# A change to a kernel

A Trainium2 kernel in raw Bass. Each change is traced through the code before it is run; then its result is given, and at the end why.

## The inputs

From the reference program:

~~~python
D_MODEL = 1024
BATCH = 1
SEQ = 256
DEPTH = 2
DEC_BATCH = 1
DEC_SEQ = 512
PAST_LEN = 128
GRID_W = 64
HEAD_DIM = 64
AXIAL_DIM = HEAD_DIM // 2
GQA_HEADS = 8
GQA_KV_HEADS = 2
GQA_GROUP = GQA_HEADS // GQA_KV_HEADS
DIFF_HEADS = 4
DIFF_V_DIM = 2 * HEAD_DIM
GQA_Q = GQA_HEADS * HEAD_DIM
GQA_KV = GQA_KV_HEADS * HEAD_DIM
DIFF_QK = DIFF_HEADS * 2 * HEAD_DIM
DIFF_V = DIFF_HEADS * DIFF_V_DIM
MIX_WIDTH = GQA_Q + DIFF_V
IN_WIDTH = GQA_Q + 2 * GQA_KV + 2 * DIFF_QK + DIFF_V
SPLITS = (GQA_Q, GQA_Q + GQA_KV, GQA_Q + 2 * GQA_KV, GQA_Q + 2 * GQA_KV + DIFF_QK, GQA_Q + 2 * GQA_KV + 2 * DIFF_QK)
D_FF = ((8 * D_MODEL + 3 * 256 - 1) // (3 * 256)) * 256
ROPE_THETA = 10000.0
Q_BLOCK = 128
NORM_EPS = 1e-6
DIFF_NORM_EPS = 1e-5
kernel_name = "hybrid_gqa_axial_diffattn_encoder"
_drawn_inputs = setup_inputs
def setup_inputs(seed: int = 0) -> dict:
    key = jax.random.key(seed)
    ks = jax.random.split(key, 18)
    f32 = jnp.float32
    def gain(k, shape):
        return 1.0 + 0.02 * jax.random.normal(k, shape, f32)
    return {
        "x_prompt": jax.random.normal(ks[0], (BATCH, SEQ, D_MODEL), f32),
        "x_sample": jax.random.normal(ks[1], (DEC_BATCH, DEC_SEQ, D_MODEL), f32),
        "w_in": jax.random.normal(ks[2], (DEPTH, D_MODEL, IN_WIDTH), f32) * D_MODEL ** -0.5,
        "w_out": jax.random.normal(ks[3], (DEPTH, MIX_WIDTH, D_MODEL), f32) * MIX_WIDTH ** -0.5,
        "attn_norm": gain(ks[4], (DEPTH, D_MODEL)),
        "gqa_q_norm": gain(ks[5], (DEPTH, HEAD_DIM)),
        "gqa_k_norm": gain(ks[6], (DEPTH, HEAD_DIM)),
        "diff_lambda_q1": 0.1 * jax.random.normal(ks[7], (DEPTH, HEAD_DIM), f32),
        "diff_lambda_k1": 0.1 * jax.random.normal(ks[8], (DEPTH, HEAD_DIM), f32),
        "diff_lambda_q2": 0.1 * jax.random.normal(ks[9], (DEPTH, HEAD_DIM), f32),
        "diff_lambda_k2": 0.1 * jax.random.normal(ks[10], (DEPTH, HEAD_DIM), f32),
        "diff_sub_norm": gain(ks[11], (DEPTH, DIFF_V_DIM)),
        "ffn_norm": gain(ks[12], (DEPTH, D_MODEL)),
        "w_gate_up": jax.random.normal(ks[13], (DEPTH, D_MODEL, 2 * D_FF), f32) * D_MODEL ** -0.5,
        "w_down": jax.random.normal(ks[14], (DEPTH, D_FF, D_MODEL), f32) * D_FF ** -0.5,
        "final_norm": gain(ks[15], (D_MODEL,)),
    }
def setup_inputs(seed=0):
    import zlib
    import numpy as np
    out = dict(_drawn_inputs(seed))
    spreads = {}
    factors = {'gqa_q_norm': 8.0,
     'gqa_k_norm': 8.0,
     'diff_lambda_q2': 4.136,
     'diff_sub_norm': 3.656,
     'ffn_norm': 3.2,
     'final_norm': 2.842}
    for name, (base, spread) in spreads.items():
        noise = np.random.default_rng([zlib.crc32(name.encode()), seed]).standard_normal(out[name].shape)
        drawn = base * np.exp(spread * noise) if base else spread * noise
        out[name] = __import__('jax').numpy.asarray(drawn.astype(out[name].dtype))
    for name, factor in factors.items():
        out[name] = (out[name] * factor).astype(out[name].dtype)
    return out
~~~

## The kernel

This version passes the check below. Parts that the changes do not touch are left out, as marked.

~~~python
import concourse.bass as bass
from concourse import mybir
from contextlib import ExitStack
# ... lines 4 to 9 stand in the diff
P = 128
D = 1024
KT = D // P
T_PROMPT, T_SAMPLE = 2, 4
T = T_PROMPT + T_SAMPLE
TOK = T * P
HALF_TOK = TOK // 2
L = 2
HD = 64
GQA_Q, GQA_KV, DIFF_QK, DIFF_V = 512, 128, 512, 512
FF = 2816
FT = FF // P
EPS, SUB_EPS = 1e-6, 1e-5
# ... lines 23 to 38 stand in the diff
          diff_sub_norm, gains, w_gate_up, w_down, ident_c, rope_c, laminit_c, y_prompt, y_sample):
    ctx = ExitStack()
    with ctx:
        def sb(name, shape, dt=F32, where=ctx):
            return where.enter_context(nc.sbuf_tensor(name, shape, dt))
        class Signal:
            def __init__(self, name, per, credit=0):
                self.sem = ctx.enter_context(nc.semaphore(name))
                self.per, self.credit = per, credit
            def at(self, l, k):
                return l * self.per + (self.credit + 1 + k)
        x = sb("x", [P, T, D])
        hT_hi = sb("hT_hi", [P, KT, TOK], F32R)
        hT_lo = sb("hT_lo", [P, KT, TOK], F32R)
        w_raw = [sb(f"w_raw{s}", [P, 1024]) for s in range(RAW)]
        w_hi = [sb(f"w_hi{s}", [P, 1024], F32R) for s in range(SPLIT)]
        w_lo = [sb(f"w_lo{s}", [P, 1024], F32R) for s in range(SPLIT)]
# ... lines 56 to 62 stand in the diff
        rope_g = sb("rope_g", [P, 4, 4, HD])
        qk_gain = sb("qk_gain", [P, 2, L, HD])
        lam_in = stage[:, 5, :].rearrange("p (i l d) -> p i l d", i=4, l=L)
        lam_prod = stage[:, 4, 0:2 * L * HD].rearrange("p (s l d) -> p s l d", s=2, l=L)
# ... lines 67 to 75 stand in the diff
        ss = sb("ss", [P, 1])
# ... lines 77 to 83 left out
        sub_eps = sb("sub_eps", [P, 1])
# ... lines 85 to 98 stand in the diff
            k_lo = sb("k_lo", [P, TOK], F32R, attn)
            mix = sb("mix", [P, T, P], F32, attn)
        with ExitStack() as ffn:
# ... lines 102 to 107 stand in the diff
        BANK_PT, BANK_O, BANK_M = 4, 6, 7
# ... lines 109 to 112 left out
        w_hi_done = Signal("w_hi_done", CHUNKS)
        w_lo_done = Signal("w_lo_done", CHUNKS, credit=RAW)
        w_used = Signal("w_used", CHUNKS - 2 * FT - 13, credit=1)
        setup = Signal("setup", 0)
        half_set = Signal("half_set", 0)
# ... lines 118 to 128 left out
        headsq_done = Signal("headsq_done", 2 * T)
        hss_done = Signal("hss_done", 2 * T)
# ... lines 131 to 134 left out
        rope_t_done = Signal("rope_t_done", 4 * T)
# ... lines 136 to 159 stand in the diff
        out_done = Signal("out_done", 2 * T)
        gate_done = Signal("gate_done", FT)
        up_done = Signal("up_done", FT)
# ... lines 163 to 170 left out
        for g, (_, _, k, _) in enumerate(PROJ):
# ... lines 172 to 192 left out
        def spread(ap, axis, n):
            shape = list(ap.shape)
            return ap.unsqueeze(axis).broadcast_to(shape[:axis] + [n] + shape[axis:])
        def one(ap):
# ... lines 197 to 202 stand in the diff
        wdn = w_down.rearrange("l (k p) c -> l p k c", p=P)
        @block.sync
        def _(sp):
# ... lines 206 to 245 left out
        def _(pool):
# ... lines 247 to 252 left out
            for i, src in enumerate((gqa_q_norm, gqa_k_norm)):
                pool.dma_start(qk_gain[:, i, :, :].rearrange("p l d -> p (l d)"),
                               row(src.rearrange("l d -> (l d)"))).then_inc(const_loaded.sem, 16)
            for i, src in enumerate((lq1, lk1, lq2, lk2)):
                pool.dma_start(lam_in[:, i, :, :].rearrange("p l d -> p (l d)"),
                               row(src.rearrange("l d -> (l d)"))).then_inc(const_loaded.sem, 16)
            pool.dma_start(sub_all[:, :, :].rearrange("p l d -> p (l d)"),
# ... lines 260 to 266 stand in the diff
                pool.wait_ge(sums_ready.sem, sums_ready.at(l, e))
# ... lines 268 to 270 left out
            def norm(l, m):
                for t in range(T):
# ... lines 273 to 279 stand in the diff
                pool.dma_start(gain[:, :], row(gains[at(l * 2 + 1), :].rearrange("o c -> (o c)"))).then_inc(gain_loaded.sem, 16)
                for g in range(2):
                    heads = PROJ[g][3]
# ... lines 283 to 298 left out
        def _(act):
            def high(l, n0, turn, used, event):
                act.wait_ge(w_loaded[n0 % RAW].sem, (l * (CHUNKS // RAW) + (turn + 1)) * 16)
                act.wait_ge(used.sem, used.at(l, event))
                act.activation(w_hi[n0 % SPLIT][:, :], w_raw[n0 % RAW][:, :], ACT.Copy).then_inc(w_hi_done.sem, 1)
# ... lines 304 to 321 left out
            def copy_qkT(l, g, t):
# ... lines 323 to 325 left out
                act.activation(qkT[:, b0:b0 + nb, t * P:(t + 1) * P],
                               bank[:, BANK_T + t % 2, 0:nb * P].rearrange("p (k q) -> p k q", q=P),
                               ACT.Copy).then_inc(qkT_done.sem, 1)
            def read_projection(l, g, t, heads):
                e = g * T + t
# ... lines 331 to 384 stand in the diff
                norm(l, 0)
                n = 0
                for g, (c0, cols, k, heads) in enumerate(PROJ):
                    for kk in range(0, KT, k):
# ... lines 389 to 392 left out
                        for t in range(T):
                            if t == 3 and last:
                                high_at(l, n + 2)
                            if last:
                                read_projection(l, g, t, heads)
                        if not last:
# ... lines 399 to 410 stand in the diff
                norm(l, 1)
                f0 = 0
                for q, F in enumerate(FF_GROUPS):
                    nb = FFN_BASE[q]
                    with act.Fori(0, F // 2) as i:
                        for j in range(2):
                            e = i * 2 + (f0 + j)
                            act.wait_ge(gate_done.sem, gate_done.at(l, e))
                            act.wait_ge(actT_lo_done.sem, actT_lo_done.at(l, e - 2))
                            act.activation(silu[:, j, :, :], bank[:, 4 * j:4 * j + 2, 0:HALF_TOK],
                                           ACT.Silu).then_inc(silu_done.sem, 1)
                            m = nb + 2 * j + 2
                            high(l, m, i + m // RAW, gate_done, e)
                            act.wait_ge(act_ready.sem, act_ready.at(l, e))
                            act.activation(one(actT_hi[:, at(i * 2 + j), :]),
                                           silu[:, j, :, :].rearrange("p a b -> p (a b)"),
                                           ACT.Copy).then_inc(actT_hi_done.sem, 1)
                            high(l, m + 1, i + (m + 1) // RAW, up_done, e)
                    for m in range(nb + 2 * F, nb + 3 * F):
                        if m + 2 < CHUNKS:
                            high_at(l, m + 2)
                    f0 += F
            for t in range(T):
                act.wait_ge(x_added.sem, x_added.at(L, -T + t))
                act.wait_ge(ms_done.sem, ms_done.at(L, t - 1))
# ... lines 436 to 438 left out
        def _(dve):
# ... lines 440 to 443 left out
            def norm(l, m):
                dve.wait_ge(gain_loaded.sem, (l * 2 + (m + 1)) * 16)
                for t in range(T + 1):
                    if t < T:
# ... lines 448 to 451 left out
                        dve.scalar_tensor_tensor(h_row[:, t % 3, :], x[:, t, :], rstd[:, :], gain[:, :], ALU.mult,
                                                 ALU.mult).then_inc(h_ready.sem, 1)
                    if t:
                        for b in range(2):
                            e = 2 * (m * T + t - 1) + b
                            dve.wait_ge(hT_hi_done.sem, hT_hi_done.at(l, e))
# ... lines 458 to 464 stand in the diff
                dve.wait_ge(proj_done.sem, proj_done.at(l, e))
                if g < 2:
                    dve.wait_ge(headsq_done.sem, headsq_done.at(l, e))
                    dve.tensor_reduce(hss[:, 0:heads], headsq[:, 0:W].rearrange("p (h d) -> p h d", d=HD), AX.X,
# ... lines 469 to 475 stand in the diff
                                      bank[:, t, 0:W].rearrange("p (h d) -> p h d", d=HD),
                                      spread(hrstd[:, 0:heads], 2, HD), ALU.mult).then_inc(xn_done.sem, 1)
# ... lines 478 to 506 left out
                else:
                    dve.tensor_tensor(stage[:, t, :], xn[:, :], rope_t[:, :], ALU.add).then_inc(rot_ready.sem, 1)
            def row_max(l, e, t):
                S = seq_of(t)[1]
                b = t % 2
# ... lines 512 to 571 stand in the diff
            def add_to_x(l, e, done, ed, t, c):
                dve.wait_ge(done.sem, done.at(l, ed))
                xs = x[:, t, c * COLS:(c + 1) * COLS]
                dve.tensor_tensor(xs, xs, bank[:, t, :], ALU.add).then_inc(x_added.sem, 1)
# ... lines 576 to 585 stand in the diff
            dve.wait_ge(x_loaded.sem, 16 * T)
            dve.sem_inc(x_added.sem, T)
            dve.wait_ge(const_loaded.sem, 16 * 10)
            pairs = lam_in[:, :, :, :].rearrange("p (s a) l d -> p s a (l d)", a=2)
            dve.tensor_tensor(lam_prod[:, :, :, :].rearrange("p s l d -> p s (l d)"), pairs[:, :, 0, :], pairs[:, :, 1, :],
                              ALU.mult).then_inc(setup.sem, 1)
            dve.wait_ge(setup.sem, 1)
            dve.tensor_reduce(lam_sum[:, :, :], lam_prod[:, :, :, :], AX.X, ALU.add).then_inc(setup.sem, 1)
# ... lines 594 to 603 stand in the diff
                    g = one(qk_gain[:, i, at(l), :])
                    dve.tensor_tensor(rope_g[:, 2 * i, :, :], rope[:, 2, :, :], spread(g, 1, 4), ALU.mult)
# ... lines 606 to 616 left out
# ... lines 617 to 635 stand in the diff
# ... lines 636 to 676 left out
        def _(pe):
# ... lines 678 to 695 left out
            def rows_product(l, t, n0, k, kt0, cols, srcT, first, last):
                hi, lo = chunk(n0, k)
                a_hi, a_lo = srcT
                for kk in range(k):
# ... lines 700 to 769 stand in the diff
            with pe.Fori(0, L) as l:
                n = 0
                transpose_rows(l, 0, 0)
                for g, (c0, cols, k, heads) in enumerate(PROJ):
                    for kk in range(0, KT, k):
                        pe.wait_ge(w_lo_done.sem, w_lo_done.at(l, n))
                        for t in range(T):
# ... lines 777 to 787 left out
                            if kk == 0 and g:
# ... lines 789 to 792 left out
                                for b in range(N_BLOCKS[g - 1]):
                                    last = pe.transpose(bank[:, BANK_T + t % 2, b * P:(b + 1) * P],
# ... lines 795 to 805 stand in the diff
# ... lines 806 to 858 left out
def _shape_constants():
# ... lines 860 to 868 left out
    rc, rs = angles(t // 64, HD // 2)
    cc, cs = angles(t % 64, HD // 2)
    tables = np.stack([np.concatenate([tc, tc], 1), np.concatenate([-ts, ts], 1),
# ... lines 872 to 878 stand in the diff
# ... lines 879 to 894 left out
~~~

## The check

Each version is built for the chip and then run in the instruction-level simulator with its race detector on. The run must end, and the outputs must be finite and agree with the reference within bounds. A version can fail by a data race, a semaphore race, a deadlock, NaN or inf, wrong values, a read of memory that it has not written, or a refusal by the build. The simulator fills memory that was never written with NaN and refuses most reads of bytes that still belong to an earlier tile.

## Change 1, to the kernel above

~~~diff
--- before.py
+++ after.py
@@ -4,6 +4,7 @@
 F32 = mybir.dt.float32
 F32R = mybir.dt.float32r
 BF16 = mybir.dt.bfloat16
+F16 = mybir.dt.float16
 ALU = mybir.AluOpType
 ACT = mybir.ActivationFunctionType
 AX = mybir.AxisListType
@@ -23,16 +24,17 @@
 PAIRS = 8
 COLS = 512
 PROJ = [(0, 512, 2, 8), (512, 256, 4, 2), (768, 512, 2, 8), (1280, 512, 2, 8), (1792, 512, 2, 0)]
-FIRST_BLOCK = [0, 4, 6, 10]
+FIRST_BLOCK = [0, 8, 4, 10]
 N_BLOCKS = [4, 2, 4, 4]
 FF_GROUPS = [8, 8, 6]
 CHUNKS_IN = sum(KT // k for _, _, k, _ in PROJ)
 CHUNKS_OUT = 2 * KT // 2
 FFN_BASE = [CHUNKS_IN + CHUNKS_OUT + sum(3 * f for f in FF_GROUPS[:q]) for q in range(3)]
 CHUNKS = CHUNKS_IN + CHUNKS_OUT + 3 * FT
-RAW = 4
+RAW = 2
 SPLIT = 2
 assert CHUNKS % RAW == 0
+P_SCALE = 2.0 ** 14
 def seq_of(t):
     return (0, T_PROMPT * P, t) if t < T_PROMPT else (T_PROMPT * P, T_SAMPLE * P, t - T_PROMPT)
 def build(nc, x_prompt, x_sample, w_in, w_out, gqa_q_norm, gqa_k_norm, lq1, lk1, lq2, lk2,
@@ -56,7 +58,7 @@
         stage = sb("stage", [P, T, COLS])
         h_row = stage[:, :, :].rearrange("p (s a) c -> p s (a c)", a=2)
         prob = stage[:, 0:4, :].rearrange("p (b h) c -> p b h c", h=2)
-        probT = stage[:, 4:6, :].rearrange("p h (k q) -> p h k q", q=P)
+        probT = stage[:, 4:6, :].bitcast(F16).rearrange("p h (s k q) -> p h s k q", s=2, q=P)
         gain = sb("gain", [P, D])
         ident = sb("ident", [P, P])
         rope = sb("rope", [P, 4, 4, HD])
@@ -67,9 +69,9 @@
         lam_sum = sb("lam_sum", [P, 2, L])
         lam_exp = sb("lam_exp", [P, 2, L])
         lam_dif = sb("lam_dif", [P, L])
-        neg_lam = sb("neg_lam", [P, L])
+        lam_w = sb("lam_w", [P, 3, L])
         laminit = sb("laminit", [P, 2, L])
-        neg_lam_l = sb("neg_lam_l", [P, 1])
+        map_w = sb("map_w", [P, 2])
         sub_all = sb("sub_all", [P, L, P])
         sub_gain = sb("sub_gain", [P, P])
         headsq = sb("headsq", [P, COLS])
@@ -85,14 +87,14 @@
         neg_max = sb("neg_max", [P, 2, 2])
         row_sum = sb("row_sum", [P, 2, 2])
         inv_sum = sb("inv_sum", [P, 3, 2])
-        neg_w2 = sb("neg_w2", [P, 1])
+        row_w = sb("row_w", [P, 2])
         oss = sb("oss", [P, 1])
         oms = sb("oms", [P, 1])
         orstd = sb("orstd", [P, 1])
         xn = sb("xn", [P, COLS])
         with ExitStack() as attn:
             qkT = sb("qkT", [P, 14, TOK], F32, attn)
-            v = sb("v", [P, T, 640], F32, attn)
+            v = [sb(f"v{i}", [P, T, 640], BF16, attn) for i in range(3)]
             q_hi = sb("q_hi", [P, TOK], F32R, attn)
             q_lo = sb("q_lo", [P, TOK], F32R, attn)
             k_hi = sb("k_hi", [P, TOK], F32R, attn)
@@ -102,6 +104,7 @@
             actT_hi = sb("actT_hi", [P, max(FF_GROUPS), TOK], F32R, ffn)
             actT_lo = sb("actT_lo", [P, max(FF_GROUPS), TOK], F32R, ffn)
             silu = sb("silu", [P, 2, 2, HALF_TOK], F32, ffn)
+        v_rest_gqa = headsq[:, COLS - P:COLS]
         rope_t = mix[:, 0:4, :].rearrange("p a b -> p (a b)")
         bank = ctx.enter_context(nc.psum_tensor("bank", [P, 8, 512], F32))
         BANK_T = 6
@@ -136,24 +139,27 @@
         rot_ready = Signal("rot_ready", 4 * T)
         rot_tr = Signal("rot_tr", 4 * T)
         qkT_done = Signal("qkT_done", 4 * T)
-        v_done = Signal("v_done", 2 * T)
-        qk_hi_done = Signal("qk_hi_done", PAIRS)
-        qk_split = Signal("qk_split", PAIRS)
+        v0_done = Signal("v0_done", 2 * T)
+        v_rest = Signal("v_rest", 2 * T)
+        v1_done = Signal("v1_done", 2 * T)
+        v2_done = Signal("v2_done", 2 * T)
+        qk_hi_done = Signal("qk_hi_done", 2 * PAIRS)
+        qk_split = Signal("qk_split", 2 * PAIRS)
         scores_done = Signal("scores_done", PAIRS * T)
         max_done = Signal("max_done", PAIRS * T)
-        exp_done = Signal("exp_done", PAIRS * T, credit=2)
+        exp_done = Signal("exp_done", PAIRS * T)
         inv_done = Signal("inv_done", PAIRS * T)
-        w2_done = Signal("w2_done", 4 * T)
+        row_w_done = Signal("row_w_done", 4 * T)
         p2_done = Signal("p2_done", 4 * T)
         p_comb = Signal("p_comb", 4 * T)
-        pT_tr = Signal("pT_tr", PAIRS * T, credit=2)
-        pT_act = Signal("pT_act", PAIRS * T)
-        pT_dve = Signal("pT_dve", 4 * T)
+        pT_tr = [Signal("pT_tr0", PAIRS * T), Signal("pT_tr1", 4 * T)]
+        pT_hi = [Signal("pT_hi0", PAIRS * T), Signal("pT_hi1", 4 * T)]
+        pT_lo = [Signal("pT_lo0", PAIRS * T), Signal("pT_lo1", 4 * T)]
         o_done = Signal("o_done", PAIRS * T, credit=1)
         oss_done = Signal("oss_done", 4 * T)
         oms_done = Signal("oms_done", 4 * T)
         orstd_done = Signal("orstd_done", 4 * T)
-        mix_ready = Signal("mix_ready", PAIRS * T, credit=1)
+        mix_ready = Signal("mix_ready", PAIRS * T, credit=3)
         mix_tr = Signal("mix_tr", 2 * PAIRS)
         mixT_hi_done = Signal("mixT_hi_done", 2 * PAIRS)
         mixT_lo_done = Signal("mixT_lo_done", 2 * PAIRS, credit=1)
@@ -197,6 +203,7 @@
             return ap.rearrange("p o c -> p (o c)")
         def at(i, n=1):
             return bass.ds(i, n)
+        PARTS = (slice(0, T_PROMPT * P), slice(T_PROMPT * P, TOK))
         win = w_in.rearrange("l (k p) c -> l p k c", p=P)
         wout = w_out.rearrange("l (k p) c -> l p k c", p=P)
         wgu = w_gate_up.rearrange("l (k p) c -> l p k c", p=P)
@@ -260,7 +267,6 @@
                            row(diff_sub_norm.rearrange("l d -> (l d)"))).then_inc(const_loaded.sem, 16)
             pool.memset(neg_half[:, :], -0.5).then_inc(half_set.sem, 1)
             pool.memset(eps_col[:, :], EPS).then_inc(half_set.sem, 1)
-            pool.memset(sub_eps[:, :], 2 * SUB_EPS).then_inc(half_set.sem, 1)
             def inverse_rms(l, e, sums, sums_ready, mean, mean_ready, out, out_ready, eps, used, used_event):
                 if used is not None:
                     pool.wait_ge(used.sem, used.at(l, used_event))
@@ -273,7 +279,7 @@
                     e = m * T + t
                     inverse_rms(l, e, ss[:, :], ss_done, ms[:, :], ms_done, rstd[:, :], rstd_done, eps_col[:, 0:1],
                                 h_ready if e else None, e - 1)
-            pool.wait_ge(half_set.sem, 3)
+            pool.wait_ge(half_set.sem, 2)
             with pool.Fori(0, L) as l:
                 norm(l, 0)
                 pool.wait_ge(h_ready.sem, h_ready.at(l, T - 1))
@@ -331,54 +337,79 @@
                 if g == 2 or g == 3:
                     return
                 act.wait_ge(proj_done.sem, proj_done.at(l, e))
-                if g == 4:
-                    act.activation(v[:, t, P:P + DIFF_V], bank[:, t, :], ACT.Copy).then_inc(v_done.sem, 1)
-                    return
                 if g == 1:
-                    act.activation(v[:, t, 0:P], bank[:, t, P:2 * P], ACT.Copy).then_inc(v_done.sem, 1)
-                if e:
-                    act.wait_ge(hss_done.sem, hss_done.at(l, e - 1))
-                act.activation(headsq[:, 0:heads * HD], bank[:, t, 0:heads * HD],
-                               ACT.Square, scale=HD ** -0.5).then_inc(headsq_done.sem, 1)
-            def exps(l, e, t):
+                    act.activation(v[0][:, t, 0:P], bank[:, t, P:2 * P], ACT.Copy).then_inc(v0_done.sem, 1)
+                elif g == 4:
+                    act.activation(v[0][:, t, P:P + DIFF_V], bank[:, t, :], ACT.Copy).then_inc(v0_done.sem, 1)
+                if g < 2:
+                    if e:
+                        act.wait_ge(hss_done.sem, hss_done.at(l, e - 1))
+                    act.activation(headsq[:, 0:heads * HD], bank[:, t, 0:heads * HD],
+                                   ACT.Square, scale=HD ** -0.5).then_inc(headsq_done.sem, 1)
+                if g in (1, 4):
+                    e = t if g == 1 else T + t
+                    act.wait_ge(v_rest.sem, v_rest.at(l, e))
+                    out, rest = (v[1][:, t, 0:P], v_rest_gqa) if g == 1 else (v[1][:, t, P:P + DIFF_V], headsq[:, :])
+                    act.activation(out, rest, ACT.Copy).then_inc(v1_done.sem, 1)
+            def exps(l, e, t, last_use):
                 S = seq_of(t)[1]
                 b = t % 2
                 act.wait_ge(max_done.sem, max_done.at(l, e))
-                act.wait_ge(pT_tr.sem, pT_tr.at(l, e - 2))
+                if last_use is not None:
+                    act.wait_ge(last_use.sem, last_use.at(l, e - 2))
                 act.activation(prob[:, b, 0, 0:S], bank[:, 2 * b, 0:S], ACT.Exp, bias=neg_max[:, b, 0:1],
                                accum_out=row_sum[:, b, 0:1])
                 act.activation(prob[:, b, 1, 0:S], bank[:, 2 * b + 1, 0:S], ACT.Exp, bias=neg_max[:, b, 1:2],
                                accum_out=row_sum[:, b, 1:2]).then_inc(exp_done.sem, 1)
-            def mixT_high(l, p, e, part):
+            def split_high(l, p, part, qb, kb):
+                cols = PARTS[part]
+                act.activation(q_hi[:, cols], one(qkT[:, at(qb), cols]), ACT.Copy, scale=HD ** -0.5)
+                act.activation(k_hi[:, cols], one(qkT[:, at(kb), cols]), ACT.Copy).then_inc(qk_hi_done.sem, 1)
+            def mixT_high(l, p, part):
                 t0, n = (0, 2) if part == 0 else (2, 4)
-                act.wait_ge(mix_tr.sem, mix_tr.at(l, 2 * e + part))
+                act.wait_ge(mix_tr.sem, mix_tr.at(l, p * 2 + part))
                 act.activation(one(hT_hi[:, at(p), t0 * P:(t0 + n) * P]), bank[:, BANK_M, 0:n * P],
                                ACT.Copy).then_inc(mixT_hi_done.sem, 1)
-            def pair(l, p, e0, gqa, qb, kb):
-                act.activation(q_hi[:, :], one(qkT[:, at(qb), :]), ACT.Copy, scale=HD ** -0.5)
-                act.activation(k_hi[:, :], one(qkT[:, at(kb), :]), ACT.Copy).then_inc(qk_hi_done.sem, 1)
-                exps(l, e0, 0)
-                exps(l, e0 + 1, 1)
+            def probT_high(l, e, t, h, b):
+                nk = seq_of(t)[1] // P
+                act.wait_ge(pT_tr[h].sem, pT_tr[h].at(l, e))
+                act.activation(probT[:, b, 0, 0:nk, :],
+                               bank[:, BANK_PT + b, 0:nk * P].rearrange("p (k q) -> p k q", q=P), ACT.Copy,
+                               scale=P_SCALE).then_inc(pT_hi[h].sem, 1)
+            def pair(l, p, gqa, following):
+                e0 = p * T
+                last_use = pT_tr[1 if gqa else 0]
                 for t in range(T + 1):
-                    if t < T:
-                        nk = seq_of(t)[1] // P
-                        act.wait_ge(pT_tr.sem, pT_tr.at(l, e0 + t))
-                        act.wait_ge(o_done.sem, o_done.at(l, e0 + t - 1))
-                        if gqa:
-                            src, dst = bank[:, BANK_PT, 0:nk * P], probT[:, 0, 0:nk, :]
-                        else:
-                            src, dst = bank[:, BANK_PT + t % 2, 0:nk * P], probT[:, t % 2, 0:nk, :]
-                        act.activation(dst, src.rearrange("p (k q) -> p k q", q=P), ACT.Copy).then_inc(pT_act.sem, 1)
+                    if not gqa and t < T:
+                        for u in ((0, 1) if t == 0 else (t + 1,) if t + 1 < T else ()):
+                            S = seq_of(u)[1]
+                            act.wait_ge(row_w_done.sem, row_w_done.at(l, e0 + (u - 4 * T)))
+                            act.activation(prob[:, u % 2, 1, 0:S], prob[:, u % 2, 1, 0:S], ACT.Copy,
+                                           scale=row_w[:, 1:2]).then_inc(p2_done.sem, 1)
                     if not gqa and t:
-                        act.wait_ge(o_done.sem, o_done.at(l, e0 + t - 1))
-                        act.wait_ge(mix_ready.sem, mix_ready.at(l, e0 + t - 2))
-                        act.activation(headsq[:, 0:P], bank[:, BANK_O, 0:P], ACT.Square, scale=1 / 8,
+                        act.wait_ge(o_done.sem, o_done.at(l, e0 + (t - 1)))
+                        act.wait_ge(mix_ready.sem, mix_ready.at(l, e0 + (t - 2)))
+                        act.activation(headsq[:, 0:P], bank[:, BANK_O, 0:P], ACT.Square, scale=1 / 8 / P_SCALE,
                                        accum_out=oss[:, :]).then_inc(oss_done.sem, 1)
+                    if gqa and t < T:
+                        act.wait_ge(o_done.sem, o_done.at(l, e0 + (t - 1)))
+                        probT_high(l, e0 + t, t, 0, 0)
+                        probT_high(l, e0 + t, t, 1, 1)
                     if t + 2 < T:
-                        exps(l, e0 + t + 2, t + 2)
+                        exps(l, e0 + (t + 2), t + 2, last_use)
+                    elif t < T and following:
+                        exps(l, e0 + (t + 2), t + 2 - T, last_use)
+                    if not gqa and t < T:
+                        act.wait_ge(o_done.sem, o_done.at(l, e0 + (t - 2)))
+                        probT_high(l, e0 + t, t, 0, t % 2)
+                    if following and t == 2:
+                        split_high(l, p + 1, 0, *following)
+                    if following and t == 4:
+                        act.wait_ge(scores_done.sem, scores_done.at(l, e0 + (T - 1)))
+                        split_high(l, p + 1, 1, *following)
                     if t == 3:
-                        mixT_high(l, p, p, 0)
-                mixT_high(l, p, p, 1)
+                        mixT_high(l, p, 0)
+                mixT_high(l, p, 1)
             with act.Fori(0, L) as l:
                 high_at(l, 0)
                 high_at(l, 1)
@@ -399,12 +430,16 @@
                             high_at(l, n + 2)
                         n += 1
                 act.wait_ge(qkT_done.sem, qkT_done.at(l, 4 * T - 1))
+                split_high(l, 0, 0, 0, 8)
+                split_high(l, 0, 1, 0, 8)
+                exps(l, 0, 0, None)
+                exps(l, 1, 1, None)
                 with act.Fori(0, 2) as kv:
                     with act.Fori(0, 2) as r:
-                        p = kv * 2 + r
-                        pair(l, p, kv * (2 * T) + r * T, True, p, kv + 4)
-                with act.Fori(0, 4) as h:
-                    pair(l, h + 4, h * T + 4 * T, False, h + 6, h + 10)
+                        pair(l, kv * 2 + r, True, (kv * 2 + r + 1, kv + r + 8))
+                with act.Fori(4, 7) as p:
+                    pair(l, p, False, (p + 1, p + 7))
+                pair(l, 7, False, None)
                 for _ in range(CHUNKS_OUT):
                     high_at(l, n + 2)
                     n += 1
@@ -458,7 +493,17 @@
                             dst = (slice(None), slice(4 * b, 4 * b + 4), slice((t - 1) * P, t * P))
                             dve.tensor_tensor(hT_lo[dst], bank[:, BANK_T + b, :].rearrange("p (k q) -> p k q", q=P),
                                               hT_hi[dst].bitcast(F32), ALU.subtract).then_inc(hT_lo_done.sem, 1)
+            def value_parts(l, e, t, cols, src, rest):
+                dve.wait_ge(v0_done.sem, v0_done.at(l, e))
+                if e:
+                    dve.wait_ge(v2_done.sem, v2_done.at(l, e - 1))
+                dve.tensor_tensor(rest, src, v[0][:, t, cols], ALU.subtract).then_inc(v_rest.sem, 1)
+                dve.wait_ge(v1_done.sem, v1_done.at(l, e))
+                dve.tensor_tensor(v[2][:, t, cols], rest, v[1][:, t, cols], ALU.subtract).then_inc(v2_done.sem, 1)
             def rotate(l, g, t, heads):
+                if g == 4:
+                    value_parts(l, T + t, t, slice(P, P + DIFF_V), bank[:, t, :], headsq[:, :])
+                    return
                 e = g * T + t
                 pos = seq_of(t)[2]
                 W = heads * HD
@@ -469,7 +514,7 @@
                                       ALU.add).then_inc(hss_done.sem, 1)
                     dve.wait_ge(hrstd_done.sem, hrstd_done.at(l, e))
                     if g == 1:
-                        dve.wait_ge(v_done.sem, v_done.at(l, t))
+                        value_parts(l, t, t, slice(0, P), bank[:, t, P:2 * P], v_rest_gqa)
                     if e:
                         dve.wait_ge(rot_ready.sem, rot_ready.at(l, e - 1))
                     dve.tensor_tensor(xn[:, 0:W].rearrange("p (h d) -> p h d", d=HD),
@@ -512,60 +557,79 @@
                 dve.wait_ge(scores_done.sem, scores_done.at(l, e))
                 dve.tensor_reduce(neg_max[:, b, :], bank[:, 2 * b:2 * b + 2, 0:S], AX.X, ALU.max,
                                   negate=True).then_inc(max_done.sem, 1)
-            def combine(l, e, ed, t, gqa):
+            def inverse_sums(l, e, t, gqa):
+                dve.wait_ge(exp_done.sem, exp_done.at(l, e))
+                dve.wait_ge(mix_ready.sem, mix_ready.at(l, e - 3))
+                dve.reciprocal(inv_sum[:, t % 3, :], row_sum[:, t % 2, :]).then_inc(inv_done.sem, 1)
+                if not gqa:
+                    dve.wait_ge(inv_done.sem, inv_done.at(l, e))
+                    dve.tensor_tensor(row_w[:, :], inv_sum[:, t % 3, :], map_w[:, :], ALU.mult).then_inc(row_w_done.sem, 1)
+            def combine(l, e, t):
                 S = seq_of(t)[1]
                 b = t % 2
-                dve.wait_ge(exp_done.sem, exp_done.at(l, e))
-                dve.reciprocal(inv_sum[:, t % 3, :], row_sum[:, b, :]).then_inc(inv_done.sem, 1)
-                if gqa:
-                    return
-                dve.wait_ge(inv_done.sem, inv_done.at(l, e))
-                dve.tensor_tensor(neg_w2[:, :], inv_sum[:, t % 3, 1:2], neg_lam_l[:, :], ALU.mult).then_inc(w2_done.sem, 1)
-                dve.wait_ge(w2_done.sem, w2_done.at(l, ed))
-                dve.tensor_scalar(prob[:, b, 1, 0:S], prob[:, b, 1, 0:S], neg_w2[:, :], None,
-                                  ALU.mult).then_inc(p2_done.sem, 1)
-                dve.wait_ge(p2_done.sem, p2_done.at(l, ed))
-                dve.scalar_tensor_tensor(prob[:, b, 0, 0:S], prob[:, b, 0, 0:S], inv_sum[:, t % 3, 0:1],
+                dve.wait_ge(p2_done.sem, p2_done.at(l, e - 4 * T))
+                dve.scalar_tensor_tensor(prob[:, b, 0, 0:S], prob[:, b, 0, 0:S], row_w[:, 0:1],
                                          prob[:, b, 1, 0:S], ALU.mult, ALU.add).then_inc(p_comb.sem, 1)
+            def probT_low(l, e, t, h, b):
+                nk = seq_of(t)[1] // P
+                dve.wait_ge(pT_hi[h].sem, pT_hi[h].at(l, e))
+                dve.scalar_tensor_tensor(probT[:, b, 1, 0:nk, :],
+                                         bank[:, BANK_PT + b, 0:nk * P].rearrange("p (k q) -> p k q", q=P), P_SCALE,
+                                         probT[:, b, 0, 0:nk, :], ALU.mult, ALU.subtract).then_inc(pT_lo[h].sem, 1)
+            def split_low(l, p, part, qb, kb):
+                cols = PARTS[part]
+                dve.wait_ge(qk_hi_done.sem, qk_hi_done.at(l, p * 2 + part))
+                dve.scalar_tensor_tensor(q_lo[:, cols], one(qkT[:, at(qb), cols]), HD ** -0.5,
+                                         q_hi[:, cols].bitcast(F32), ALU.mult, ALU.subtract)
+                dve.tensor_tensor(k_lo[:, cols], one(qkT[:, at(kb), cols]), k_hi[:, cols].bitcast(F32),
+                                  ALU.subtract).then_inc(qk_split.sem, 1)
             def mixT_low(l, p, part):
                 t0, n = (0, 2) if part == 0 else (2, 4)
-                dve.wait_ge(mixT_hi_done.sem, mixT_hi_done.at(l, 2 * p + part))
+                dve.wait_ge(mixT_hi_done.sem, mixT_hi_done.at(l, p * 2 + part))
                 dve.tensor_tensor(one(hT_lo[:, at(p), t0 * P:(t0 + n) * P]), bank[:, BANK_M, 0:n * P],
                                   one(hT_hi[:, at(p), t0 * P:(t0 + n) * P]).bitcast(F32),
                                   ALU.subtract).then_inc(mixT_lo_done.sem, 1)
-            def pair(l, p, e0, ed0, gqa, qb, kb):
-                dve.wait_ge(qk_hi_done.sem, qk_hi_done.at(l, p))
-                dve.scalar_tensor_tensor(q_lo[:, :], one(qkT[:, at(qb), :]), HD ** -0.5, q_hi[:, :].bitcast(F32),
-                                         ALU.mult, ALU.subtract)
-                dve.tensor_tensor(k_lo[:, :], one(qkT[:, at(kb), :]), k_hi[:, :].bitcast(F32),
-                                  ALU.subtract).then_inc(qk_split.sem, 1)
-                row_max(l, e0, 0)
-                row_max(l, e0 + 1, 1)
-                combine(l, e0, ed0, 0, gqa)
+            def take_product(l, e, u, gqa):
+                if gqa:
+                    dve.wait_ge(o_done.sem, o_done.at(l, e))
+                    dve.scalar_tensor_tensor(mix[:, u, :].rearrange("p (h d) -> p h d", d=HD),
+                                             bank[:, BANK_O, 0:P].rearrange("p (h d) -> p h d", d=HD), 1 / P_SCALE,
+                                             spread(inv_sum[:, u % 3, :], 2, HD), ALU.mult,
+                                             ALU.mult).then_inc(mix_ready.sem, 1)
+                else:
+                    dve.wait_ge(orstd_done.sem, orstd_done.at(l, e - 4 * T))
+                    dve.scalar_tensor_tensor(mix[:, u, :], bank[:, BANK_O, 0:P], orstd[:, :], sub_gain[:, :],
+                                             ALU.mult, ALU.mult).then_inc(mix_ready.sem, 1)
+            def pair(l, p, gqa, following):
+                e0 = p * T
                 for t in range(T + 1):
+                    if t == 0:
+                        inverse_sums(l, e0, 0, gqa)
+                        if not gqa:
+                            combine(l, e0, 0)
                     if t + 1 < T:
-                        combine(l, e0 + t + 1, ed0 + t + 1, t + 1, gqa)
-                    if gqa and t < T:
-                        nk = seq_of(t)[1] // P
-                        dve.wait_ge(pT_tr.sem, pT_tr.at(l, e0 + t))
-                        dve.wait_ge(o_done.sem, o_done.at(l, e0 + t - 1))
-                        dve.tensor_copy(probT[:, 1, 0:nk, :], bank[:, BANK_PT + 1, 0:nk * P].rearrange(
-                            "p (k q) -> p k q", q=P)).then_inc(pT_dve.sem, 1)
-                    if t:
-                        u = t - 1
-                        e = e0 + u
-                        if gqa:
-                            dve.wait_ge(o_done.sem, o_done.at(l, e))
-                            dve.wait_ge(inv_done.sem, inv_done.at(l, e))
-                            dve.tensor_tensor(mix[:, u, :].rearrange("p (h d) -> p h d", d=HD),
-                                              bank[:, BANK_O, 0:P].rearrange("p (h d) -> p h d", d=HD),
-                                              spread(inv_sum[:, u % 3, :], 2, HD), ALU.mult).then_inc(mix_ready.sem, 1)
-                        else:
-                            dve.wait_ge(orstd_done.sem, orstd_done.at(l, ed0 + u))
-                            dve.scalar_tensor_tensor(mix[:, u, :], bank[:, BANK_O, 0:P], orstd[:, :], sub_gain[:, :],
-                                                     ALU.mult, ALU.mult).then_inc(mix_ready.sem, 1)
+                        inverse_sums(l, e0 + (t + 1), t + 1, gqa)
                     if t + 2 < T:
-                        row_max(l, e0 + t + 2, t + 2)
+                        row_max(l, e0 + (t + 2), t + 2)
+                    elif t < T and following:
+                        row_max(l, e0 + (t + 2), t + 2 - T)
+                    if gqa:
+                        if t:
+                            take_product(l, e0 + (t - 1), t - 1, gqa)
+                        if t < T:
+                            probT_low(l, e0 + t, t, 0, 0)
+                            probT_low(l, e0 + t, t, 1, 1)
+                    else:
+                        if t + 1 < T:
+                            combine(l, e0 + (t + 1), t + 1)
+                        if t < T:
+                            probT_low(l, e0 + t, t, 0, t % 2)
+                        if t:
+                            take_product(l, e0 + (t - 1), t - 1, gqa)
+                    if following and t == 2:
+                        split_low(l, p + 1, 0, *following)
+                    if following and t == 4:
+                        split_low(l, p + 1, 1, *following)
                     if t == 3:
                         mixT_low(l, p, 0)
                 mixT_low(l, p, 1)
@@ -576,10 +640,8 @@
             dve.sem_inc(w_lo_done.sem, RAW)
             dve.sem_inc(w_used.sem, 1)
             dve.sem_inc(down_done.sem, 1)
-            dve.sem_inc(exp_done.sem, 2)
-            dve.sem_inc(pT_tr.sem, 2)
             dve.sem_inc(o_done.sem, 1)
-            dve.sem_inc(mix_ready.sem, 1)
+            dve.sem_inc(mix_ready.sem, 3)
             dve.sem_inc(mixT_lo_done.sem, 1)
             dve.sem_inc(act_ready.sem, 2)
             dve.sem_inc(actT_lo_done.sem, 2)
@@ -594,10 +656,20 @@
             dve.wait_ge(lam_exp_done.sem, 1)
             dve.tensor_tensor(lam_dif[:, :], lam_exp[:, 1, :], lam_exp[:, 0, :], ALU.subtract).then_inc(setup.sem, 1)
             dve.wait_ge(setup.sem, 3)
-            dve.tensor_tensor(neg_lam[:, :], lam_dif[:, :], laminit[:, 0, :], ALU.subtract).then_inc(setup.sem, 1)
+            dve.tensor_tensor(lam_dif[:, :], lam_dif[:, :], laminit[:, 0, :], ALU.subtract).then_inc(setup.sem, 1)
             dve.wait_ge(setup.sem, 4)
+            dve.tensor_scalar(lam_w[:, 0, :], lam_dif[:, :], -1.0, 1.0, ALU.mult, ALU.max).then_inc(setup.sem, 1)
+            dve.wait_ge(setup.sem, 5)
+            dve.tensor_tensor(lam_w[:, 0, :], lam_w[:, 0, :], lam_dif[:, :], ALU.max).then_inc(setup.sem, 1)
+            dve.wait_ge(setup.sem, 6)
+            dve.reciprocal(lam_w[:, 1, :], lam_w[:, 0, :]).then_inc(setup.sem, 1)
+            dve.wait_ge(setup.sem, 7)
+            dve.tensor_tensor(lam_w[:, 2, :], lam_w[:, 1, :], lam_dif[:, :], ALU.mult).then_inc(setup.sem, 1)
+            dve.tensor_tensor(lam_w[:, 0, :], lam_w[:, 1, :], lam_w[:, 1, :], ALU.mult).then_inc(setup.sem, 1)
+            dve.wait_ge(setup.sem, 9)
             with dve.Fori(0, L) as l:
-                dve.tensor_copy(neg_lam_l[:, :], neg_lam[:, at(l)])
+                dve.tensor_copy(map_w[:, :], lam_w[:, 1:3, at(l)].rearrange("p s l -> p (s l)"))
+                dve.tensor_scalar(sub_eps[:, :], lam_w[:, 0, at(l)], 2 * SUB_EPS, None, ALU.mult)
                 dve.tensor_tensor(sub_gain[:, :], one(sub_all[:, at(l), :]), laminit[:, 1, at(l)].broadcast_to([P, P]),
                                   ALU.mult)
                 for i in range(2):
@@ -617,19 +689,23 @@
                 n = 0
                 for g, (c0, cols, k, heads) in enumerate(PROJ):
                     for kk in range(0, KT, k):
-                        last = kk == KT - k and g < 4
+                        last = kk == KT - k
                         for t in range(3 if last else 0):
                             rotate(l, g, t, heads)
                         low(l, n + 2, n + 2)
                         for t in range(3 if last else T, T):
                             rotate(l, g, t, heads)
                         n += 1
+                split_low(l, 0, 0, 0, 8)
+                split_low(l, 0, 1, 0, 8)
+                row_max(l, 0, 0)
+                row_max(l, 1, 1)
                 with dve.Fori(0, 2) as kv:
                     with dve.Fori(0, 2) as r:
-                        p = kv * 2 + r
-                        pair(l, p, kv * (2 * T) + r * T, 0, True, p, kv + 4)
-                with dve.Fori(0, 4) as h:
-                    pair(l, h + 4, h * T + 4 * T, h * T, False, h + 6, h + 10)
+                        pair(l, kv * 2 + r, True, (kv * 2 + r + 1, kv + r + 8))
+                with dve.Fori(4, 7) as p:
+                    pair(l, p, False, (p + 1, p + 7))
+                pair(l, 7, False, None)
                 for c in range(2):
                     for kk in range(0, KT, 2):
                         if kk == KT - 2:
@@ -700,70 +776,70 @@
                     i = mm3(bank[:, t, 0:cols], a_hi[:, kt0 + kk, t * P:(t + 1) * P], a_lo[:, kt0 + kk, t * P:(t + 1) * P],
                             hi[:, kk, :], lo[:, kk, :], first and kk == 0, last and kk == k - 1)
                 return i
-            def scores(l, e, t, p):
+            def scores(l, e, t, split, banks_used):
                 k0, S, _ = seq_of(t)
                 b = t % 2
-                pe.wait_ge(exp_done.sem, exp_done.at(l, e - 2))
+                if split is not None:
+                    pe.wait_ge(qk_split.sem, qk_split.at(l, split))
+                if banks_used:
+                    pe.wait_ge(exp_done.sem, exp_done.at(l, e - 2))
                 for h in range(2):
                     rows = slice(h * HD, (h + 1) * HD)
                     i = mm3(bank[:, 2 * b + h, 0:S], q_hi[rows, t * P:(t + 1) * P], q_lo[rows, t * P:(t + 1) * P],
                             k_hi[rows, k0:k0 + S], k_lo[rows, k0:k0 + S], True, True)
                 i.then_inc(scores_done.sem, 1)
-            def transpose_mix(l, p, e0, part):
+            def transpose_mix(l, p, part):
                 t0, n = (0, 2) if part == 0 else (2, 4)
-                pe.wait_ge(mix_ready.sem, mix_ready.at(l, e0 + t0 + n - 1))
-                pe.wait_ge(mixT_lo_done.sem, mixT_lo_done.at(l, 2 * p + part - 1))
+                pe.wait_ge(mix_ready.sem, mix_ready.at(l, p * T + (t0 + n - 1)))
+                pe.wait_ge(mixT_lo_done.sem, mixT_lo_done.at(l, p * 2 + (part - 1)))
                 for t in range(n):
                     last = pe.transpose(bank[:, BANK_M, t * P:(t + 1) * P], mix[:, t0 + t, :], ident[:, :])
                 last.then_inc(mix_tr.sem, 1)
-            def pair(l, p, e0, ed0, gqa, vcol):
-                pe.wait_ge(v_done.sem, v_done.at(l, 2 * T - 1))
-                pe.wait_ge(qk_split.sem, qk_split.at(l, p))
-                scores(l, e0, 0, p)
-                scores(l, e0 + 1, 1, p)
-                for t in range(T + 1):
+            def transpose_prob(l, e, t, gqa):
+                b = t % 2
+                nk = seq_of(t)[1] // P
+                if gqa:
+                    pe.wait_ge(exp_done.sem, exp_done.at(l, e))
+                else:
+                    pe.wait_ge(p_comb.sem, p_comb.at(l, e - 4 * T))
+                    if t >= 2:
+                        pe.wait_ge(pT_lo[0].sem, pT_lo[0].at(l, e - 2))
+                for h in range(2 if gqa else 1):
+                    if gqa and t:
+                        pe.wait_ge(pT_lo[h].sem, pT_lo[h].at(l, e - 1))
+                    for k in range(nk):
+                        last = pe.transpose(bank[:, BANK_PT + (h if gqa else b), k * P:(k + 1) * P],
+                                            prob[:, b, h, k * P:(k + 1) * P], ident[:, :])
+                    last.then_inc(pT_tr[h].sem, 1)
+            def product(l, e, t, gqa, vcol):
+                k0, S, _ = seq_of(t)
+                pe.wait_ge(mix_ready.sem, mix_ready.at(l, e - 1))
+                for h in range(2 if gqa else 1):
+                    pe.wait_ge(pT_lo[h].sem, pT_lo[h].at(l, e))
+                    width = HD if gqa else P
+                    out = bank[:, BANK_O, h * width:(h + 1) * width]
+                    b = h if gqa else t % 2
+                    terms = [(k, a, i) for k in range(S // P) for a, i in ((0, 0), (0, 1), (0, 2), (1, 0), (1, 1))]
+                    for k, a, i in terms:
+                        last = pe.matmul(out, probT[:, b, a, k, :], v[i][:, k0 // P + k, at(vcol, width)],
+                                         start=(k, a, i) == terms[0], stop=(k, a, i) == terms[-1])
+                last.then_inc(o_done.sem, 1)
+            def pair(l, p, gqa, following, vcol):
+                e0 = p * T
+                for t in range(T):
                     if t + 2 < T:
-                        scores(l, e0 + t + 2, t + 2, p)
-                    if t < T:
-                        e = e0 + t
-                        b = t % 2
-                        nk = seq_of(t)[1] // P
-                        if gqa:
-                            pe.wait_ge(exp_done.sem, exp_done.at(l, e))
-                            if t:
-                                pe.wait_ge(pT_act.sem, pT_act.at(l, e - 1))
-                                pe.wait_ge(pT_dve.sem, pT_dve.at(l, e - 1))
-                        else:
-                            pe.wait_ge(p_comb.sem, p_comb.at(l, ed0 + t))
-                            if t >= 2:
-                                pe.wait_ge(pT_act.sem, pT_act.at(l, e - 2))
-                        for h in range(2 if gqa else 1):
-                            dst = BANK_PT + (h if gqa else b)
-                            for k in range(nk):
-                                last = pe.transpose(bank[:, dst, k * P:(k + 1) * P],
-                                                    prob[:, b, h, k * P:(k + 1) * P], ident[:, :])
-                        last.then_inc(pT_tr.sem, 1)
+                        scores(l, e0 + (t + 2), t + 2, p * 2 + 1 if t == 0 else None, True)
+                    elif following and t == 4:
+                        scores(l, e0 + T, 0, p * 2 + 2, True)
                     if t:
-                        u = t - 1
-                        e = e0 + u
-                        k0, S, _ = seq_of(u)
-                        nk, kt0 = S // P, k0 // P
-                        pe.wait_ge(pT_act.sem, pT_act.at(l, e))
-                        pe.wait_ge(mix_ready.sem, mix_ready.at(l, e - 1))
-                        if gqa:
-                            pe.wait_ge(pT_dve.sem, pT_dve.at(l, e))
-                            for h in range(2):
-                                for k in range(nk):
-                                    last = pe.matmul(bank[:, BANK_O, h * HD:(h + 1) * HD], probT[:, h, k, :],
-                                                     v[:, kt0 + k, at(vcol, HD)], start=k == 0, stop=k == nk - 1)
-                        else:
-                            for k in range(nk):
-                                last = pe.matmul(bank[:, BANK_O, 0:P], probT[:, u % 2, k, :],
-                                                 v[:, kt0 + k, at(vcol, P)], start=k == 0, stop=k == nk - 1)
-                        last.then_inc(o_done.sem, 1)
+                        product(l, e0 + (t - 1), t - 1, gqa, vcol)
+                    transpose_prob(l, e0 + t, t, gqa)
                     if t == 3:
-                        transpose_mix(l, p, e0, 0)
-                transpose_mix(l, p, e0, 1)
+                        transpose_mix(l, p, 0)
+                if following:
+                    scores(l, e0 + (T + 1), 1, None, True)
+                product(l, e0 + (T - 1), T - 1, gqa, vcol)
+                transpose_mix(l, p, 1)
             hT = (hT_hi, hT_lo)
             actT = (actT_hi, actT_lo)
             pe.wait_ge(const_loaded.sem, 16 * 10)
@@ -795,11 +871,15 @@
                                                         stage[:, t, b * P:(b + 1) * P], ident[:, :])
                                 last.then_inc(rot_tr.sem, 1)
                         n += 1
+                pe.wait_ge(v2_done.sem, v2_done.at(l, 2 * T - 1))
+                scores(l, 0, 0, 0, False)
+                scores(l, 1, 1, None, False)
                 with pe.Fori(0, 2) as kv:
                     with pe.Fori(0, 2) as r:
-                        pair(l, kv * 2 + r, kv * (2 * T) + r * T, 0, True, kv * HD)
-                with pe.Fori(0, 4) as h:
-                    pair(l, h + 4, h * T + 4 * T, h * T, False, h * P + P)
+                        pair(l, kv * 2 + r, True, True, kv * HD)
+                with pe.Fori(4, 7) as p:
+                    pair(l, p, False, True, p * P - 3 * P)
+                pair(l, 7, False, False, 4 * P)
                 pe.wait_ge(mixT_lo_done.sem, mixT_lo_done.at(l, 2 * PAIRS - 1))
                 for c in range(2):
                     for kk in range(0, KT, 2):
@@ -872,7 +952,7 @@
                        np.concatenate([rc, rc, cc, cc], 1), np.concatenate([-rs, rs, -cs, cs], 1)])
     rope = np.ascontiguousarray(tables.reshape(4, T_SAMPLE, P, HD).transpose(2, 0, 1, 3)).astype(f)
     init = [0.8 - 0.6 * math.exp(-0.3 * l) for l in range(L)]
-    laminit = np.broadcast_to(np.array([init, [(1.0 - i) * math.sqrt(2.0) for i in init]], f), (P, 2, L)).copy()
+    laminit = np.broadcast_to(np.array([init, [(1.0 - i) * math.sqrt(2.0) / P_SCALE for i in init]], f), (P, 2, L)).copy()
     return {"ident": np.eye(P, dtype=f), "rope": rope, "laminit": laminit}
 def kernel(**inputs):
     import numpy as _np
~~~

### Trace

1. The hunks, in order.
 - F16 is added. FIRST_BLOCK becomes [0,8,4,10], RAW 4→2, P_SCALE 2^14.
 - `probT` becomes an F16 view of `stage[:, 4:6]`; `neg_lam` becomes `lam_w`, `map_w`, `row_w`.
 - `v` becomes three BF16 tensors; `v_rest_gqa` aliases `headsq[:, 384:512]`.
 - Signals: v0/v_rest/v1/v2, `qk_hi_done` and `qk_split` per half, `pT_*` lists, `mix_ready` credit 3, `exp_done` and `pT_tr` without credit.
 - Pool: the `sub_eps` memset goes and the wait becomes 2.
 - Act, DVE, PE: projection reads, split, scores, exp, transposes and products are re-pipelined over pairs. Setup computes `lam_w`; the second row of `laminit` is divided by P_SCALE.

2. Sizes. A `stage` row is 512 fp32 = 2048 B = 1024 F16 = 2·4·128, so `probT` is [P,2,2,4,128] and fits. Three bf16 `v` tensors take 3·6·640·2 = 23040 B against 15360 B, so 7680 B more; RAW falling by 2 frees 8192 B. Space does not grow.

3. RAW=2. Is the chunk count even? CHUNKS_IN = 4+2+4+4+4 = 18, CHUNKS_OUT = 8, 3·22 = 66, total 92, so the assert holds. The FFN loop in act uses `m = nb + 2*j + 2` with `i + m // RAW`. One trip of `i` covers 4 gate/up chunks (two f, two chunks each), which needs a turn step of 4/RAW: 1 at RAW=4, 2 at RAW=2. The quoted line stays `high(l, m, i + m // RAW, gate_done, e)`, in code that the diff leaves unchanged.

4. Turn by hand, q=0, nb = 26. At i=0, j=0: m=28, slot 28%2=0, turn 14, wait (l·46+15)·16 on `w_loaded[0]`. Chunk 28 is use 14 of slot 0, so that is right. At i=1, j=0 the chunk is 32, use 16 of slot 0, and the right wait is (l·46+17)·16. The code asks for turn 1+14 = 15, so (l·46+16)·16, one load short. At i=3 the chunk is 40, use 20; the code asks for turn 17, three short.

5. Does another wait order act's read of `w_raw` after its load? `high` waits `w_loaded`, then `used.at(l, e)`, which is PE progress on gate or up products. PE's chunk 28 product cannot start before chunk 28 is split, but that says nothing of chunk 32's load. For chunk 32 act holds `gate_done` of e=2 (chunk 30's product). The loader refills a raw slot after its former contents are split, so the load of 32 is issued after chunk 30 is split, and nothing in these waits says it has landed. `w_loaded[0]` at 16 loads means chunk 30 landed, not chunk 32. The act read of `w_raw[0]` can thus overlap the DMA write of chunk 32. The Trainium skill's DMA page says data has landed only at the full semaphore count.

6. Question: is the chunk sequence in the FFN really two per f? FFN_BASE adds 3·f per group, and `for m in range(nb + 2 * F, nb + 3 * F)` follows the loop, so 2F gate/up chunks come first. With `for j in range(2)`, e = 2i+j+f0, and each e splits m and m+1. Trip i therefore covers nb+4i+2 to nb+4i+5. At the old RAW=4 this is exactly one turn per slot per trip, which confirms the formula is specific to 4. The slot index is also checked: nb+4i+2j+2 modulo 2 equals m modulo 2, so slots stay right and only the turn is wrong.

7. The loader on sync (lines 206 to 245) is left out. It could have had a RAW-dependent form, but act's turn is printed: in `high` the factor `l * (CHUNKS // RAW)` counts one completion per chunk on that slot, so `w_loaded` counts every load by 16. The short wait holds whatever form the loader takes.

8. DVE credit: `w_lo_done` has credit=RAW and `dve.sem_inc(w_lo_done.sem, RAW)`; both follow the constant. The loader's waits on it are unseen.

9. `v_rest_gqa` aliases `headsq[:, 384:512]`. For g=1 the Square writes only columns 0:128. The g=0 Square of t=5 writes 0:512 and DVE reads it before `hss_done`; DVE then writes `rest` in order behind `headsq_done` for g=1, so this closes. For g=4, DVE writes all of `headsq`; the last g=1 read of `v_rest` precedes it through `v2_done.at(l, e-1)`.

10. `mix_ready` credit 3: DVE waits at e-3 in `inverse_sums`; for e=0 the value needed is l·48+1, already met by the 3 credits. `inv_sum` slot t%3 then waits for the product of e-3. `row_sum[t%2]` is rewritten by exps of e+2. With gqa, act's `pT_tr[1].at(e)` follows PE's `exp_done` and not `inv_done`, yet act's earlier `probT_high` for e waits `o_done(e-1)`, and PE's product e-1 needs `pT_lo(e-1)`, which DVE issues after `inverse_sums(e)`. The reciprocal for e is issued first on the in-order DVE queue, so this closes.

11. Key block for gqa: FIRST_BLOCK[1]=8 with two blocks gives 8, 9. The following index kv+r+8 yields pair 1: 8, pair 2: 9, pair 3: 9, pair 4: 10. Query for pair 4 is block 4, which is FIRST_BLOCK[2]; p+7 gives 11 for pair 5. These agree.

12. `lam_w`: w = max(-d, 1, d), slices 1/w and d/w, epsilon scaled by 1/w². The Square scale 1/8/P_SCALE gives twice the mean square, matching `2 * SUB_EPS`, and `laminit` divides the gain by P_SCALE. F16 holds 2^14. Values agree.

13. Weighing. The attention rewrite closes where traced. The fault is the act turn at RAW=2: from the FFN loop's second trip, `w_loaded` is awaited one load short, and further short on each later trip, so the read of `w_raw` is unordered with the DMA that fills it. The race detector should meet this before values are compared, on the first layer. A stale read giving wrong values ranks behind it.

Verdict before the run: it fails with a data race (chance of passing: 6 in 100).

### Result

The version failed with a data race.

~~~text
RaceCondition: Single-core race (core 0)
READ(w_raw0) without proper synchronization with prior op WRITE(w_raw0) that updates w_loaded0 to 272, but this READ only waited on w_loaded0 >= 256. The prior op is SDMA packets on HWDGE queue of SP (qSPDynamicHW) engines 0,1,2,3,4,5,6,7,8,9,10,11,12,13,14,15 (#38 on engine 0).
Prior Instruction I-317 :  SP DMACopy out=[dt.float32@w_raw0_set:[[1024, 128], [128, 8], [1, 128]], R64[SP_bcreg0_lo:SP_bcreg0_hi]] in=[dt.float32@in_w_gate_up_dram_set:R[SP_tmp_315][[5632, 128], [720896, 8], [1, 128]], R64[SP_bcreg0_lo:SP_bcreg0_hi]] queue=qSPDynamicHW mode=Copy oob_is_err=True cce_op=AluOpType.bypass single_packet=False ant_dge_precooked=True  update:S[w_loaded0]+=16
Current Instruction I-2009 : ACT Activation wait:S[gate_done]>=R[Activation_tmp_1996] out=[dt.float32r@w_hi0_set:[[1024, 128], [1, 1024]]] in=[dt.float32@w_raw0_set:[[1024, 128], [1, 1024]], 0, 1, 0] func=ActivationFunctionType.Copy  update:S[w_hi_done]++1
~~~

## Trying a fix

Steps 3 to 6 found it. `w_raw0` and `w_loaded0` are slot 0; 272 is 17 loads, which chunk 32 needs at `l` = 0, `i` = 1, while act's wait asked for 256. Both `high` turns still advance by one per four-chunk trip, where `RAW = 2` needs two.

~~~diff
--- before.py
+++ after.py
@@ -456,10 +456,10 @@
                                            ACT.Silu).then_inc(silu_done.sem, 1)
                             m = nb + 2 * j + 2
-                            high(l, m, i + m // RAW, gate_done, e)
+                            high(l, m, i * (4 // RAW) + m // RAW, gate_done, e)
                             act.wait_ge(act_ready.sem, act_ready.at(l, e))
                             act.activation(one(actT_hi[:, at(i * 2 + j), :]),
                                            silu[:, j, :, :].rearrange("p a b -> p (a b)"),
                                            ACT.Copy).then_inc(actT_hi_done.sem, 1)
-                            high(l, m + 1, i + (m + 1) // RAW, up_done, e)
+                            high(l, m + 1, i * (4 // RAW) + (m + 1) // RAW, up_done, e)
                     for m in range(nb + 2 * F, nb + 3 * F):
                         if m + 2 < CHUNKS:
~~~

At `i` = 1, chunks 32 and 33 now ask for turn 16, hence 272 on their slots; chunk 40 gets turn 20. The same step serves every group because `m` carries its base. No memory or increment changes. The attention passes appear ordered and the loader reached its seventeenth load of slot 0. The left-out loader and low-part loops could still hide a constant tied to four slots, and the values of the new float16 and bfloat16 products have not yet been compared. Chance of passing: 82 in 100.

The patched version passed the check.

The run confirms the turn step: both `high` calls in act's FFN loop now wait for their own chunk's load, and no second fault showed in the check. The patch cures the fault; it keeps `RAW = 2` and the attention rewrite, and the only overlap it gives up is the unsafe read. The patched version was not run on a chip. The printed lines show no other place to mend.

## Why change 1 failed

The deciding rule is the code's own count: in `high`, the awaited turn must be the use number of the chunk being read, at 16 per load. The loop index therefore has to be multiplied by the uses per slot per trip, 4/RAW. At RAW=4 that factor was one, which is what protected these lines.

A chip would be exposed too: the Trainium skill's DMA page says data has landed only at the full semaphore count, so Act could split old or partly written weights. How often this would happen on a chip was not measured.

The trace in hindsight. Steps 3, 4 and 6 decided it and hold.

Step 10 is false where it says "PE's product e-1 needs `pT_lo(e-1)`, which DVE issues after `inverse_sums(e)`". At a pair's first tile, e=e0, DVE issues `probT_low` for e0-1 in the previous pair, before `inverse_sums(l, e0, 0, gqa)`. What closes `row_sum` is `max_done` of e+2, since `row_max` for e+2 follows the sums of e on DVE, also at a pair's last tile.

Step 5's account of when the loader refills a slot rests on left-out lines; the message confirms only the missing order. The patched version's pass settles the checker's view of the attention rewrite.

To carry over. When a change alters a ring's slot count, recompute every hand-written turn inside runtime loops. Where every trip uses a slot the same whole number of times, the turn must advance by that number per trip. Check it at the second trip, since the first trip can be right by itself.
